# A change to a kernel

A Trainium2 kernel in raw Bass. Each change is traced through the code before it is run; then its result is given, and at the end why.

## The inputs

From the reference program:

~~~python
D_MODEL = 1024
BATCH = 1
SEQ = 512
DEPTH = 2
CHUNK = 64
N_MIXERS = 2
S5_GROUP = 16
S5_GROUPS = D_MODEL // S5_GROUP
S5_STATE = 64
S5_DT_MIN = 0.001
S5_DT_MAX = 0.1
S5_LAMBDA_RE_MAX = -1e-4
DA_HEADS = 8
DA_HEAD_DIM = D_MODEL // DA_HEADS // 2
DA_V_DIM = 2 * DA_HEAD_DIM
ROPE_THETA = 10000.0
Q_BLOCK = 128
MAX_POS_OFFSET = 65536
D_FF = 2816
CONV_WIDTH = 3
EPS = 1e-6
N_S5 = (DEPTH + 1) // 2
N_DA = DEPTH // 2
kernel_name = "hybrid_s5_diffattn_convffn_block"
~~~

The reference program's inputs, by name, type and shape:

~~~text
x: float32 [1, 512, 1024]
c: float32 [1, 1024]
positions: int32 [1, 512]
ada_w: float32 [2, 1024, 6144]
ada_b: float32 [2, 6144]
norm_g: float32 [2, 4, 1024]
s5_a_re: float32 [1, 64, 64]
s5_a_im: float32 [1, 64, 64]
s5_log_dt: float32 [1, 64]
s5_b_re: float32 [1, 64, 64, 16]
s5_b_im: float32 [1, 64, 64, 16]
s5_c_re: float32 [1, 64, 16, 64]
s5_c_im: float32 [1, 64, 16, 64]
s5_d: float32 [1, 1024]
s5_w_glu: float32 [1, 1024, 2048]
da_w_qkv: float32 [1, 1024, 3072]
da_w_o: float32 [1, 1024, 1024]
da_lq1: float32 [1, 64]
da_lk1: float32 [1, 64]
da_lq2: float32 [1, 64]
da_lk2: float32 [1, 64]
da_subln_g: float32 [1, 128]
ffn_w_in: float32 [2, 1024, 5632]
ffn_conv_w: float32 [2, 3, 5632]
ffn_conv_b: float32 [2, 5632]
ffn_w_out: float32 [2, 2816, 1024]
~~~

## The kernel

This version passes the check below. Parts that the changes do not touch are left out, as marked.

~~~python
import math
from contextlib import ExitStack
from functools import partial
import numpy as np
import concourse.bass as bass
from concourse import mybir
F32 = mybir.dt.float32
F32R = mybir.dt.float32r
I32 = mybir.dt.int32
ALU = mybir.AluOpType
ACT = mybir.ActivationFunctionType
AXX = mybir.AxisListType.X
P = 128
D = 1024
SEQ = 512
KT = D // P
# ... lines 17 to 20 left out
CG = 16
GROUPS = D // CG
PAIRS = GROUPS // 2
BL = 8
NB = SEQ // BL
OCTS = 4
PO = PAIRS // OCTS
LAM_MAX = -1e-4
HEADS = 8
HD = 64
# ... lines 31 to 53 left out
def build(nc, a, out_t):
    ctx = ExitStack()
    with ctx:
# ... lines 57 to 66 left out
        def sem(name):
            return ctx.enter_context(nc.semaphore(name))
# ... lines 69 to 88 left out
        rot_c = at("rot_c", [P, PAIRS, NB], F32, x_at)
        rot_s = at("rot_s", [P, PAIRS, NB], F32, x_at + PAIRS * NB * 4)
        lb_re = at("lb_re", [P, PAIRS, BL, CG], F32, h_at)
        lb_im = at("lb_im", [P, PAIRS, BL, CG], F32, h_at + PAIRS * BL * CG * 4)
        o = big_at
        u = at("u", [P, GROUPS, NB], F32, o); o += GROUPS * NB * 4
        cl_re = at("cl_re", [P, PAIRS, BL + 1, CG], F32, o); o += PAIRS * (BL + 1) * CG * 4
        cl_im = at("cl_im", [P, PAIRS, BL + 1, CG], F32, o); o += PAIRS * (BL + 1) * CG * 4
        toep, kpad, bd = [], None, []
        for i in range(2):
            toep.append(at(f"toep{i}", [P, 2 * PO, BL * CG], F32, o))
            if i == 0:
                bd = [at("bd_re", [P, PAIRS, 2 * CG], F32, o),
                      at("bd_im", [P, PAIRS, 2 * CG], F32, o + PAIRS * 2 * CG * 4)]
            else:
                kpad = at("kpad", [P, KT, (2 * BL - 1) * CG], F32, o)
            o += 2 * PO * BL * CG * 4
        pw_re = at("pw_re", [P, BL + 1, PAIRS], F32, o)
        pw_im = at("pw_im", [P, BL + 1, PAIRS], F32, o + (BL + 1) * PAIRS * 4)
        v_re = at("v_re", [P, PO * NB], F32, o); o += PO * NB * 4
        v_ni = at("v_ni", [P, PO * NB], F32, o); o += PO * NB * 4
        bc_par = at("bc_par", [P, 4, PAIRS, CG], F32, o)
        hx = []
        for i in range(2):
            hx.append(at(f"hx{i}", [P, 2, PO, NB + 1], F32, o)); o += 2 * PO * (NB + 1) * 4
        bb = at("bb", [P, 2, PAIRS, CG], F32, o)
        z = at("z", [P, BL, PO, CG], F32, o); o += BL * PO * CG * 4
        decay = at("decay", [P, PO, NB], F32, o); o += PO * NB * 4
        sel16 = at("sel16", [P, BL, CG], F32, o); o += P * 4
# ... lines 118 to 134 left out
        ca = sb("ca", [P, 2, SEQ])
        cb = sb("cb", [P, 2, SEQ])
        sq = sb("sq", [P, 2, SEQ])
        ssum = sb("ssum", [P, SEQ])
        qk_raw, o_sb = ca, sq[:, 1, :]
        s5_at = place(2 * SEQ * 4)
        s5s = at("s5s", [P, 32, PAIRS], F32, s5_at)
# ... lines 142 to 152 left out
        dskip = sb("dskip", [P, KT])
        col = sb("col", [P, 8])
        nwt = sb("nwt", [P, 4, NB])
        stat = sb("stat", [P, 48])
        gmask = sb("gmask", [P, BL])
# ... lines 158 to 160 left out
        psum = ctx.enter_context(nc.psum_tensor("psum", [P, 8, 512], F32))
        krows = nc.dram_tensor("toeplitz_rows", [D, (2 * BL - 1) * CG], F32).ap()
        raw_landed = [sem("raw_landed0"), sem("raw_landed1")]
        split_hi, split_lo, unit_done = sem("split_hi"), sem("split_lo"), sem("unit_done")
        ada_landed = [sem("ada_landed0"), sem("ada_landed1")]
        ada_used, ada_added, acc_clear = sem("ada_used"), sem("ada_added"), sem("acc_clear")
        par_in, small_in, u_in, x_in, bc_in = (sem("par_in"), sem("small_in"), sem("u_in"),
                                               sem("x_in"), sem("bc_in"))
# ... lines 169 to 181 stand in the diff
        kzero = sem("kzero")
        toep_in = [sem("toep_in0"), sem("toep_in1")]
        usq_ready, usq_added, usum_ready, uvar_psum = (sem("usq_ready"), sem("usq_added"),
# ... lines 185 to 191 stand in the diff
        sq_ready, sq_added, sq_summed, diag_ready, rs_psum = (
            sem("sq_ready"), sem("sq_added"), sem("sq_summed"), sem("diag_ready"), sem("rs_psum"))
        x_dve, x_pool, gated, t_ready, h_aff, h_hi, h_lo_dve, h_lo_pool = (
            sem("x_dve"), sem("x_pool"), sem("gated"), sem("t_ready"), sem("h_aff"), sem("h_hi"),
# ... lines 196 to 217 left out
        def wait(eng, s, n):
            if isinstance(n, int) and n <= 0:
                return
            eng.wait_ge(s, n)
# ... lines 222 to 240 left out
            else:
                eng.wait_ge(x_dve, (KT - len(POOL_X)) * r + f + 1 - n)
        def wait_low(eng, r, f):
            eng.wait_ge(h_lo_pool if f % 2 else h_lo_dve, KT // 2 * r + f // 2 + 1)
# ... lines 245 to 250 stand in the diff
            sp.dma_start(s5s[:, 0:3, :], a["s5_par"]).then_inc(par_in, 16)
            sp.dma_start(bc_par[:], a["s5_bc"]).then_inc(bc_in, 16)
            sp.dma_start(u[:], a["x_blocks"].rearrange("p (g b) -> p g b", g=GROUPS)).then_inc(u_in, 16)
            def load_ada0(n):
                wait(sp, ada_used, n - 1)
# ... lines 256 to 270 stand in the diff
            for n in range(2):
# ... lines 272 to 278 stand in the diff
                sp.dma_start(raw[:, s, :], a["units"][n]).then_inc(raw_landed[s], 16)
            def load_ada(m, s):
                wait(sp, ada_added, m - 1)
                sp.dma_start(ada_ring[:, s, :], a["ada_w"][m + N_ADA_PE]).then_inc(ada_landed[s], 16)
            sp.wait_ge(y5_psum, OCTS)
# ... lines 284 to 293 left out
            pairs(sp, 0, N_GLU + 10, load_both)
            pairs(sp, N_GLU + 14, U_V + 2, load_unit)
            sp.wait_ge(unit_done, U_V)
            sp.dma_start(pos_i[:], a["positions"].partition_broadcast(P)).then_inc(pos_in, 16)
            sp.dma_start(lam_par[:], a["lam_par"].partition_broadcast(P)).then_inc(lam_in, 16)
            pairs(sp, U_V + 2, U_QK + 4, load_unit)
            def swap(h, s, half):
                sp.wait_ge(raw_copied, 2 * h + 2)
                if not isinstance(h, int) or h >= 1:
                    sp.wait_ge(qk_ready, 2 * h)
                for q in range(4):
                    sp.dma_start(qk_sw[32 * (q ^ 1):32 * (q ^ 1) + 32, :, :],
# ... lines 306 to 311 left out
            for f in range(KT):
                wait_x(sp, 3, f)
                sp.dma_start(out_t[P * f:P * (f + 1), :], x[:, f, :]).then_inc(out_stored, 16)
            sp.wait_ge(out_stored, 16 * KT)
        @block.gpsimd
        def _(pool):
            steps = [0]
            def link(ins):
                steps[0] += 1
                ins.then_inc(pool_step, 1)
                pool.wait_ge(pool_step, steps[0])
# ... lines 323 to 327 left out
            nc.gpsimd.memset(rot_c[:, :, 0], 1.0).then_inc(rot_init, 1)
            nc.gpsimd.memset(rot_s[:, :, 0], 0.0).then_inc(rot_init, 1)
            for q in range(8):
                pool.wait_ge(usq_ready, q + 1)
                if q == 0:
                    nc.gpsimd.tensor_copy(ssum[:], sq[:, 0, :]).then_inc(usq_added, 1)
                else:
                    pool.wait_ge(usq_added, q)
                    nc.gpsimd.tensor_tensor(ssum[:], ssum[:], sq[:, q % 2, :], ALU.add).then_inc(usq_added, 1)
            pool.wait_ge(pw_ready, 1)
            pool.wait_ge(bb_ready, 1)
            ta = cb[:, 0, :].rearrange("p (g c) -> p g c", c=CG)
# ... lines 340 to 355 stand in the diff
            while m < NB:
                n = min(m, NB - 1 - m)
                t = cb[:, :, :].rearrange("p a s -> p (a s)")[:, 0:PAIRS * n].rearrange("p (g b) -> p g b", b=n)
                em_c = rot_c[:, :, m:m + 1].broadcast_to([P, PAIRS, n])
                em_s = rot_s[:, :, m:m + 1].broadcast_to([P, PAIRS, n])
                oc, os = rot_c[:, :, m + 1:m + 1 + n], rot_s[:, :, m + 1:m + 1 + n]
                ic, is_ = rot_c[:, :, 1:1 + n], rot_s[:, :, 1:1 + n]
                if n > 0:
                    link(nc.gpsimd.tensor_tensor(oc, ic, em_c, ALU.mult))
                    link(nc.gpsimd.tensor_tensor(t, is_, em_s, ALU.mult))
                    link(nc.gpsimd.tensor_tensor(oc, oc, t, ALU.subtract))
                    link(nc.gpsimd.tensor_tensor(os, ic, em_s, ALU.mult))
                    link(nc.gpsimd.tensor_tensor(t, is_, em_c, ALU.mult))
# ... lines 369 to 374 stand in the diff
                    pool.wait_ge(sq_ready, q + 1)
                    if f == 0:
                        wait(pool, sq_summed, n_summed(stat_))
                        nc.gpsimd.tensor_copy(ssum[:], sq[:, q % 2, :]).then_inc(sq_added, 1)
                    else:
                        pool.wait_ge(sq_added, n_added(stat_) + f)
                        nc.gpsimd.tensor_tensor(ssum[:], ssum[:], sq[:, q % 2, :], ALU.add).then_inc(sq_added, 1)
# ... lines 382 to 385 left out
            def h_low(k):
                for f in range(1, KT, 2):
                    pool.wait_ge(h_hi, KT * k + f + 1)
                    nc.gpsimd.tensor_tensor(hlo[:, f, :], cb[:, f // 2 % 2, :], hhi[:, f, :].bitcast(F32),
                                            ALU.subtract).then_inc(h_lo_pool, 1)
            def ffn_low(layer, lo=0, hi=JT):
                def body(j, s, half):
                    pool.wait_ge(gelu_done, j + (layer * JT + 1))
                    pool.wait_ge(conv_done, 2 * j + (2 * layer * JT + 2))
                    nc.gpsimd.tensor_tensor(ca[:, s, :], ca[:, s, :], cb[:, s, :], ALU.mult).then_inc(g_ready, 1)
                    pool.wait_ge(g_hi, j + (layer * JT + 1))
                    nc.gpsimd.tensor_tensor(glo[:, j, :], ca[:, s, :], ghi[:, j, :].bitcast(F32),
                                            ALU.subtract).then_inc(g_lo, 1)
                pairs(pool, lo, hi, body)
            pool.wait_ge(zt_psum, OCTS)
# ... lines 401 to 431 left out
            def o_low(h, s):
                pool.wait_ge(ot_hi, h + 1)
                nc.gpsimd.tensor_tensor(olo[:, h, :], cb[:, s, :], ohi[:, h, :].bitcast(F32),
                                        ALU.subtract).then_inc(ot_lo, 1)
# ... lines 436 to 454 left out
        def _(act):
            A = nc.scalar.activation
            for i, (dst, name) in enumerate(((cond[:, 0, :], "c_cols"), (ada_b[:], "ada_b"),
                                             (norm_g[:], "norm_g"), (dskip[:], "d_cols"),
                                             (convp[:], "conv_par"), (sub_g[:], "sub_g"),
                                             (rope_c[:], "rope_c"))):
                act.dma_start(dst, a[name]).then_inc(small_in, 16)
            act.wait_ge(par_in, 16)
            A(s5s[:, 3, :], s5s[:, 2, :], ACT.Tanh, scale=1.0 / 16).then_inc(tanh_ready, 1)
            act.wait_ge(small_in, 16 * 7)
            A(cond[:, 1, :], cond[:, 0, :], ACT.Silu).then_inc(cond_ready, 1)
            act.wait_ge(u_in, 16)
            uf = u[:, :, :].rearrange("p g b -> p (g b)")
            for q in range(8):
                wait(act, usq_added, q - 1)
                A(sq[:, q % 2, :], uf[:, SEQ * q:SEQ * (q + 1)], ACT.Square).then_inc(usq_ready, 1)
            act.wait_ge(tanh_arg, 1)
# ... lines 472 to 486 stand in the diff
                    act.wait_ge(unit_done, n - 1)
                A(whi[:, s, :], raw[:, s, :], ACT.Copy).then_inc(split_hi, 1)
            def z_steps(piece):
                act.wait_ge(y5_psum, piece + 1)
                wait(act, zt_psum, piece)
                for b in range(2):
                    A(z[:, :, 4 * b:4 * b + 4, :].rearrange("p t g c -> p g t c"),
                      psum[:, 4 + b, :].rearrange("p (g t c) -> p g t c", g=4, t=BL),
                      ACT.Gelu_apprx_tanh).then_inc(z_ready, 1)
            def zt_steps(piece):
                for b in range(2):
                    act.wait_ge(zt_psum, piece + 1)
                    for g2 in range(2):
                        dst = hhi[:, 2 * piece + g2, :].rearrange("p (b t) -> p t b", t=BL)
                        src = psum[:, 2 + b, :].rearrange("p (t g b) -> p g t b", t=4, g=2)
                        ins = A(dst[:, 4 * b:4 * b + 4, :], src[:, g2], ACT.Copy)
                    ins.then_inc(zt_hi, 1)
            for piece in range(OCTS):
                z_steps(piece)
                zt_steps(piece)
            act.wait_ge(in_psum, OCTS)
            for n in range(2):
                split_high(n, n, 0)
            def square(stat_, f, src):
# ... lines 511 to 517 left out
                A(sq[:, q % 2, :], src, ACT.Square).then_inc(sq_ready, 1)
            def glu(i, s, half, last=False):
# ... lines 520 to 522 left out
                A(ca[:, s, :], psum[:, 2 * s + 1, :], ACT.Sigmoid).then_inc(sig_ready, 1)
# ... lines 524 to 528 left out
                A(sq[:, s, :], y_glu[:, i, :], ACT.Square).then_inc(sq_ready, 1)
# ... lines 530 to 536 left out
            def next_input(r):
# ... lines 538 to 540 left out
                layer, c0 = shift_col(r)
                for f in range(KT):
# ... lines 543 to 549 left out
                    A(hhi[:, f, :], ca[:, f % 2, :], ACT.Identity, bias=shift).then_inc(h_hi, 1)
            def ffn(layer):
                n0, g0 = U_FIN[layer], layer * JT
                def body(j, s, half):
# ... lines 554 to 556 left out
                    for i, dst in enumerate((ca, cb)):
                        A(dst[:, s, :], psum[:, 2 * s + i, :], ACT.Identity,
                          scale=convp[:, layer, j, i, 2:3], bias=convp[:, layer, j, i, 3:4]).then_inc(tap2, 1)
                    split_high(j + (n0 + 2), s, half + n0 // 2 + 1)
                    act.wait_ge(conv_done, 2 * j + (2 * g0 + 1))
                    A(ca[:, s, :], ca[:, s, :], ACT.Gelu_apprx_tanh).then_inc(gelu_done, 1)
                    act.wait_ge(g_ready, j + (g0 + 1))
                    A(ghi[:, j, :], ca[:, s, :], ACT.Copy).then_inc(g_hi, 1)
# ... lines 565 to 586 left out
            A(sinb[:], sinb[:], ACT.Sin).then_inc(rope_sin, 1)
            A(cosb[:], cosb[:], ACT.Sin).then_inc(rope_sin, 1)
            act.wait_ge(lam_arg, 1)
            A(col[:, 3:5], col[:, 1:3], ACT.Exp).then_inc(lam_exp, 1)
            for m in range(1, N_V):
                split_high(n + m + 2, m % 2, (n + m + 2) // 2)
            def copy_projections(h, s):
# ... lines 594 to 597 left out
                for i in range(2):
                    A(qk_raw[:, i, :], psum[:, 2 * s + i, :], ACT.Copy,
                      scale=HD ** -0.5 if i == 0 else 1.0).then_inc(raw_copied, 1)
# ... lines 601 to 607 left out
            def out_copy(h, s):
                act.wait_ge(ot_psum, h + 1)
                act.wait_ge(ot_lo, h + 1)
                A(cb[:, s, :], psum[:, 6, :], ACT.Copy, scale=sub_g[:, 0:1]).then_inc(ot_copied, 1)
            def out_high(h, s):
                act.wait_ge(ot_copied, h + 1)
                A(ohi[:, h, :], cb[:, s, :], ACT.Copy).then_inc(ot_hi, 1)
            def exps(h, qt):
# ... lines 616 to 619 left out
                for c in range(2):
                    ins = A(prob[:, pb, c, 0:width], psum[:, 4 + c, 0:width], ACT.Exp,
                            bias=stat[:, 8 * pb + 2 + c:8 * pb + 3 + c],
                            accum_out=stat[:, 8 * pb + 4 + c:8 * pb + 5 + c])
                    ins.then_inc(exp_done, 1)
            def turned(h, qt):
# ... lines 626 to 629 left out
                A(att_t[:, pb, 0:width], psum[:, 6, 0:width], ACT.Copy).then_inc(attt_copied, 1)
            def copy_output(h):
# ... lines 632 to 634 left out
                A(sq[:, 0, :], psum[:, 7, :], ACT.Square).then_inc(osq_done, 1)
                A(o_sb, psum[:, 7, :], ACT.Copy).then_inc(o_copied, 1)
# ... lines 637 to 685 left out
        def _(dve):
            steps = [0]
            TT, TS, STT = nc.vector.tensor_tensor, nc.vector.tensor_scalar, nc.vector.scalar_tensor_tensor
            def count(ins):
                steps[0] += 1
                return ins.then_inc(dve_step, 1)
            def here():
                dve.wait_ge(dve_step, steps[0])
            def link(ins):
                count(ins)
                here()
            def signal(s):
                here()
                dve.sem_inc(s, 1)
            def rsqrt(dst, src, scale, lk):
                w = dst.shape[1]
                v, t = nwt[:, 0, 0:w], nwt[:, 1, 0:w]
                lk(TS(v, src, scale, EPS, ALU.mult, ALU.add))
                lk(TS(t.bitcast(I32), v.bitcast(I32), 1, None, ALU.logical_shift_right))
                lk(TS(dst.bitcast(I32), t.bitcast(I32), -1.0, RSQRT_MAGIC, ALU.mult, ALU.add))
                for i in range(3):
                    lk(TT(t, dst, dst, ALU.mult))
                    lk(STT(t, t, -0.5, v, ALU.mult, ALU.mult))
                    lk(STT(dst, t, 1.5, dst, ALU.add, ALU.mult))
            def reduced(dst_sin, dst_cos, ang, t, lk):
# ... lines 711 to 715 left out
                lk(TS(dst_sin, dst_sin, PI_CLAMP, -PI_CLAMP, ALU.min, ALU.max))
                lk(STT(dst_cos, dst_sin, -1.0, dst_sin, ALU.mult, ALU.max))
                lk(TS(dst_cos, dst_cos, -1.0, math.pi / 2, ALU.mult, ALU.add))
            dve.wait_ge(ident_ready, 1)
# ... lines 720 to 725 stand in the diff
            nc.vector.memset(kpad[:, :, 0:(BL - 1) * CG], 0.0).then_inc(kzero, 1)
            S = [s5s[:, i, :] for i in range(32)]
            a_re, a_im = S[0], S[1]
            dt, lam_re, dre, dim_ = S[4], S[5], S[6], S[7]
# ... lines 730 to 739 left out
            link(TS(lam_re, a_re, LAM_MAX, None, ALU.min))
            TT(dre, lam_re, dt, ALU.mult).then_inc(tanh_arg, 1)
            link(TT(dim_, a_im, dt, ALU.mult))
            link(TS(S[27], dim_, float(BL), None, ALU.mult))
# ... lines 744 to 749 stand in the diff
            link(TT(S[18], mag, mag, ALU.mult))
            link(TT(S[18], S[18], S[18], ALU.mult))
            link(TT(S[18], S[18], S[18], ALU.mult))
            dve.wait_ge(sine_ready, 1)
            count(nc.vector.memset(pw_re[:, 0, :], 1.0))
            count(nc.vector.memset(pw_im[:, 0, :], 0.0))
            count(TT(pw_re[:, 1, :], mag, S[14], ALU.mult))
            link(TT(pw_im[:, 1, :], mag, S[13], ALU.mult))
            dve.wait_ge(rot_init, 2)
            nc.vector.tensor_copy(rot_s[:, :, 1], S[15]).then_inc(rot_copy, 1)
            dve.wait_ge(rot_copy, 1)
            nc.vector.tensor_copy(rot_c[:, :, 1], S[16]).then_inc(rot_first, 1)
            for m in (1, 2, 4):
                def over(v):
                    return v.broadcast_to([P, m, PAIRS])
                qr, qi = over(pw_re[:, m:m + 1, :]), over(pw_im[:, m:m + 1, :])
                pr, pi = pw_re[:, 1:1 + m, :], pw_im[:, 1:1 + m, :]
                nr, ni = pw_re[:, m + 1:2 * m + 1, :], pw_im[:, m + 1:2 * m + 1, :]
                ta, tb = s5s[:, 20:20 + m, :], s5s[:, 24:24 + m, :]
                count(TT(nr, pr, qr, ALU.mult))
                count(TT(ta, pi, qi, ALU.mult))
                count(TT(ni, pr, qi, ALU.mult))
                link(TT(tb, pi, qr, ALU.mult))
                count(TT(nr, nr, ta, ALU.subtract))
                link(TT(ni, ni, tb, ALU.add))
            f_re, f_im = S[20], S[21]
            count(TT(t0, lam_re, lam_re, ALU.mult))
# ... lines 777 to 779 left out
            link(TS(t1, pw_re[:, 1, :], -1.0, None, ALU.add))
            count(TT(f_re, t1, lam_re, ALU.mult))
            link(TT(t2, pw_im[:, 1, :], a_im, ALU.mult))
            link(TT(f_re, f_re, t2, ALU.add))
            count(TT(f_re, f_re, t0, ALU.mult))
            count(TT(f_im, pw_im[:, 1, :], lam_re, ALU.mult))
            link(TT(t2, t1, a_im, ALU.mult))
            link(TT(f_im, f_im, t2, ALU.subtract))
            link(TT(f_im, f_im, t0, ALU.mult))
            signal(pw_ready)
            def over_c(v):
                return v.unsqueeze(2).broadcast_to([P, PAIRS, CG])
            ta = ca[:, 0, :].rearrange("p (g c) -> p g c", c=CG)
            tb = ca[:, 1, :].rearrange("p (g c) -> p g c", c=CG)
            def complex_rows(dr, di, pr, pi, vr, vi, done=None):
                count(TT(dr, pr, vr, ALU.mult))
                count(TT(ta, pi, vi, ALU.mult))
                count(TT(di, pr, vi, ALU.mult))
                link(TT(tb, pi, vr, ALU.mult))
                count(TT(dr, dr, ta, ALU.subtract))
                link(TT(di, di, tb, ALU.add))
            dve.wait_ge(bc_in, 16)
            complex_rows(bb[:, 0], bb[:, 1], over_c(f_re), over_c(f_im), bc_par[:, 0], bc_par[:, 1])
            for g2 in range(2):
                rows = slice(64 * g2, 64 * g2 + 64)
                cols = slice(CG * g2, CG * g2 + CG)
                nc.vector.tensor_copy(bd[0][rows, :, cols], bb[rows, 0]).then_inc(bd_ready, 1)
# ... lines 807 to 834 stand in the diff
                    link(TT(modt[:, layer, c], psum[:, 7, 48 * layer + KT * ch:48 * layer + KT * ch + KT],
                            ada_b[:, layer, c], ALU.add))
                for ch in chunks:
                    sub, kind = ch // 3, ch % 3
                    c = slice(KT * ch, KT * ch + KT)
                    if kind == 1:
                        link(STT(pre_a[:, 2 * layer + sub, :], modt[:, layer, c], 1.0,
                                 norm_g[:, layer, 2 * sub, :], ALU.add, ALU.mult))
                    if kind == 2:
                        link(TT(gate[:, 2 * layer + sub, :], modt[:, layer, c],
                                norm_g[:, layer, 2 * sub + 1, :], ALU.mult))
            dve.wait_ge(ada_used, N_ADA_PE)
            modulation(0, (0, 1))
            um = ca[:, 0, 0:2 * GROUPS].rearrange("p (a t g) -> p a t g", a=2, t=KT)
# ... lines 849 to 866 stand in the diff
            W = PO * NB
            def flat(v):
                return v.rearrange("p g b -> p (g b)")
            def split_low(n, s, half):
                dve.wait_ge(split_hi, n + 1)
                TT(wlo[:, s, :], raw[:, s, :], whi[:, s, :].bitcast(F32), ALU.subtract).then_inc(split_lo, 1)
            def zt_low(piece):
                for b in range(2):
                    dve.wait_ge(zt_hi, 2 * piece + b + 1)
                    for g2 in range(2):
                        src = psum[:, 2 + b, :].rearrange("p (t g b) -> p g t b", t=4, g=2)[:, g2]
                        dst = hlo[:, 2 * piece + g2, :].rearrange("p (b t) -> p t b", t=BL)
                        hi = hhi[:, 2 * piece + g2, :].bitcast(F32).rearrange("p (b t) -> p t b", t=BL)
                        ins = TT(dst[:, 4 * b:4 * b + 4, :], src, hi[:, 4 * b:4 * b + 4, :], ALU.subtract)
                    ins.then_inc(zt_lo, 1)
            for piece in range(OCTS):
                g = slice(PO * piece, PO * piece + PO)
                rc, rs = rot_c[:, g, :], rot_s[:, g, :]
                here()
                link(nc.vector.tensor_copy(decay[:], S[18][:, g].unsqueeze(2).broadcast_to([P, PO, NB])))
                count(nc.vector.memset(decay[:, :, 0], 0.0))
                dve.wait_ge(in_psum, piece + 1)
                ire = psum[:, 0, :].rearrange("p (g b) -> p g b", g=PO)
                iim = psum[:, 1, :].rearrange("p (g b) -> p g b", g=PO)
                vr = v_re[:].rearrange("p (g b) -> p g b", g=PO)
# ... lines 892 to 897 stand in the diff
                TT(t_b, iim, rc, ALU.mult).then_inc(in_read, 1)
                dve.wait_ge(in_read, piece + 1)
                here()
                count(TT(vr, vr, t_a, ALU.add))
# ... lines 902 to 921 stand in the diff
            def ada_step(m, e, k, slot):
                dve.wait_ge(ada_landed[e], 16 * k[1])
                wait(dve, ada_added, m)
# ... lines 925 to 931 left out
            def glu(i, s, half, ada=True):
                dve.wait_ge(sig_ready, i + 1)
                TT(y_glu[:, i, :], psum[:, 2 * s, :], ca[:, s, :], ALU.mult).then_inc(y_ready, 1)
# ... lines 935 to 943 left out
            def spread_rsqrt(stat_):
                dve.wait_ge(sq_summed, n_summed(stat_ + 1))
                rsqrt(stat[:, 16:16 + QT], psum[:, 4, 0:QT], 1.0, link)
                TT(diag[:], ident[:].unsqueeze(1).broadcast_to([P, QT, P]),
                   stat[:, 16:16 + QT].unsqueeze(2).broadcast_to([P, QT, P]), ALU.mult).then_inc(diag_ready, 1)
# ... lines 949 to 970 left out
            def pre_norm(r):
                spread_rsqrt(2 * r + 1)
                layer, c0 = shift_col(r)
                def low(f):
                    dve.wait_ge(h_hi, KT * r + f + 1)
                    STT(hlo[:, f, :], ca[:, f % 2, :], modt[:, layer, c0 + f:c0 + f + 1],
                        hhi[:, f, :].bitcast(F32), ALU.add, ALU.subtract).then_inc(h_lo_dve, 1)
# ... lines 978 to 1047 left out
            nc.vector.tensor_reduce(col[:, 1:3], lp, AXX, ALU.add).then_inc(lam_arg, 1)
# ... lines 1049 to 1076 left out
            def head_norm(h):
# ... lines 1078 to 1099 left out
                TT(on[:], o_sb.rearrange("p (t e) -> p t e", t=QT),
                   d.unsqueeze(2).broadcast_to([P, QT, P]), ALU.mult).then_inc(on_ready, 1)
# ... lines 1102 to 1151 left out
        def _(pe):
            M = nc.tensor.matmul
            def ada_unit(n, s):
                pe.wait_ge(ada_landed[s], 16 * (n // 2) + 16)
                for f in range(2):
                    for k in range(KT):
                        ins = M(psum[:, 7, 2 * n + f:2 * n + f + 1],
# ... lines 1159 to 1161 left out
            def reduce_acc(slot, col0):
                for f in range(THIRD):
                    ins = M(psum[:, 7, col0 + f:col0 + f + 1], ada_acc[:, slot, P * f:P * f + P],
                            ones[:, 0:1], start=True, stop=True)
                ins.then_inc(mod_psum, 1)
            pe.wait_ge(cond_ready, 1)
            for n in range(N_ADA_PE):
                ada_unit(n, n % 2)
                if n == 3:
# ... lines 1171 to 1190 stand in the diff
                for q in range(4):
# ... lines 1192 to 1197 stand in the diff
                wait(pe, in_read, piece)
                for i, inb in enumerate((inb_re, inb_im)):
                    for j in range(PO):
                        for g2 in range(2):
                            gp = PO * piece + j
                            ins = M(psum[64 * g2:64 * g2 + 64, i, NB * j:NB * j + NB],
                                    inb[:, gp, 64 * g2:64 * g2 + 64], u[:, 2 * gp + g2, :],
                                    start=True, stop=True)
                ins.then_inc(in_psum, 1)
# ... lines 1207 to 1213 stand in the diff
                        rows = slice(64 * g2, 64 * g2 + 64)
                        out = psum[rows, 4 + j // 4, P * (j % 4):P * (j % 4) + P]
                        M(out, u[:, 2 * gp + g2, :], toep[piece % 2][:, 2 * j + g2, :], start=True,
                          stop=False, skip_group_check=True)
                        for i, cl in enumerate((cl_re, cl_im)):
                            ins = M(out, hx[piece % 2][rows, i, j, 0:NB],
                                    cl[rows, gp, 1:, :].rearrange("p k c -> p (k c)"), start=False,
                                    stop=(i == 1), skip_group_check=True)
                ins.then_inc(y5_psum, 1)
            def back(piece):
                pe.wait_ge(z_ready, 2 * piece + 2)
                wait(pe, zt_lo, 2 * piece)
                for t in range(BL):
                    ins = nc.tensor.transpose(psum[:, 2 + t // 4, P * (t % 4):P * (t % 4) + P],
# ... lines 1228 to 1238 stand in the diff
                out = psum[:, 2 * s + half, :]
                M(out, whi[:, s, w], hi[:, k, :], start=(k == 0), stop=False)
                M(out, whi[:, s, w], lo[:, k, :], start=False, stop=False)
                return M(out, wlo[:, s, w], hi[:, k, :], start=False, stop=(k == KT - 1))
# ... lines 1243 to 1257 left out
            pe.wait_ge(zt_lo, 2 * OCTS)
# ... lines 1259 to 1261 left out
            def statistic(stat_):
                tiles = [ssum[:]] if pooled(stat_) else []
# ... lines 1264 to 1330 left out
            for m in range(N_V):
                s = m % 2
                pe.wait_ge(split_lo, U_V + m + 1)
                wait(pe, v_copied, 2 * (m - 1))
# ... lines 1335 to 1337 left out
                for t, k in order:
# ... lines 1339 to 1343 left out
                    M(out, hhi[:, k, tok], whi[:, s, w], start=(k == 0 and t % 2 == 0), stop=False,
                      skip_group_check=True)
                    M(out, hlo[:, k, tok], whi[:, s, w], start=False, stop=False, skip_group_check=True)
                    ins = M(out, hhi[:, k, tok], wlo[:, s, w], start=False, stop=(k == KT - 1),
                            skip_group_check=True)
# ... lines 1349 to 1522 left out
~~~

## The check

Each version is built for the chip and then run in the instruction-level simulator with its race detector on. The run must end, and the outputs must be finite and agree with the reference within bounds. A version can fail by a data race, a semaphore race, a deadlock, NaN or inf, wrong values, a read of memory that it has not written, or a refusal by the build. The simulator fills memory that was never written with NaN and refuses most reads of bytes that still belong to an earlier tile. The race detector takes semaphore waits and drains, with what follows from them, as order. Queue order serves between TensorE's matmuls and transposes, except in the row-tile case below; on another engine it does not order a compute instruction's write after an earlier compute instruction's read, whatever the distance. It also counts as data races, when nothing orders them, two engines on one PSUM bank and 32-partition quadrant, reads included; two matmuls from different row tiles of one tiling mode into one bank and quadrant; and two Pool instructions in which different Q7 cores both read or both write the same 16 partitions, the cores being counted from each operand's start partition. A wait on an engine's compute instruction covers its earlier compute instructions. Most reads of SBUF or PSUM bytes last written under another tensor's name are refused, padding included.

## Change 1, to the kernel above

~~~diff
--- before.py
+++ after.py
@@ -169,13 +169,16 @@
         pos_in, lam_in = sem("pos_in"), sem("lam_in")
         out_stored = sem("out_stored")
         dve_step, act_step, pool_step = sem("dve_step"), sem("act_step"), sem("pool_step")
+        sel_ready = sem("sel_ready")
         ident_ready, const_ready, cond_ready = (sem("ident_ready"), sem("const_ready"),
                                                 sem("cond_ready"))
         tanh_ready, sine_arg, sine_ready = sem("tanh_ready"), sem("sine_arg"), sem("sine_ready")
         tanh_arg = sem("tanh_arg")
-        pw_ready, bb_ready, bd_ready, cl_ready = (sem("pw_ready"), sem("bb_ready"),
-                                                  sem("bd_ready"), sem("cl_ready"))
-        lb_ready, rot_ready = sem("lb_ready"), sem("rot_ready")
+        pw_ready, bb_ready, bd_ready = sem("pw_ready"), sem("bb_ready"), sem("bd_ready")
+        lb_dve, lb_pool, cl_dve, cl_pool, row0_ready, rot_ready = (
+            sem("lb_dve"), sem("lb_pool"), sem("cl_dve"), sem("cl_pool"), sem("row0_ready"),
+            sem("rot_ready"))
+        u_normed, uab_ready = sem("u_normed"), sem("uab_ready")
         inb_psum, inb_ready = sem("inb_psum"), sem("inb_ready")
         k_psum, k_copied, k_ready, k_stored = (sem("k_psum"), sem("k_copied"), sem("k_ready"),
                                                sem("k_stored"))
@@ -185,7 +188,8 @@
                                                        sem("usum_ready"), sem("uvar_psum"))
         mod_psum, mod_ready = sem("mod_psum"), sem("mod_ready")
         umod_rhs, umod_psum, u_ready = sem("umod_rhs"), sem("umod_psum"), sem("u_ready")
-        in_psum, in_read, hx_ready = sem("in_psum"), sem("in_read"), sem("hx_ready")
+        in_psum, in_read, hx_re, hx_im, scanned = (sem("in_psum"), sem("in_read"), sem("hx_re"),
+                                                   sem("hx_im"), sem("scanned"))
         y5_psum, z_ready, zt_psum, zt_hi, zt_lo = (sem("y5_psum"), sem("z_ready"),
                                                    sem("zt_psum"), sem("zt_hi"), sem("zt_lo"))
         sig_ready, y_ready = sem("sig_ready"), sem("y_ready")
@@ -245,6 +249,7 @@
         def shift_col(r):
             layer, ffn = (r + 1) // 2, (r + 1) % 2
             return layer, 24 * ffn
+        POOL_LB, POOL_CL = (6, 7), (7, 8)
         block = ctx.enter_context(nc.Block())
         @block.sync
         def _(sp):
@@ -256,15 +261,17 @@
                 sp.dma_start(ada0_raw[:, n % 2, :], a["ada_w"][n]).then_inc(ada_landed[n % 2], 16)
             for n in range(N_ADA_PE):
                 load_ada0(n)
-            sp.wait_ge(k_ready, 1)
-            sp.dma_start(krows.rearrange("(t p) k -> p t k", p=P), kpad[:]).then_inc(k_stored, 16)
-            sp.wait_ge(k_stored, 16)
+            kt = krows.rearrange("(t p) k -> p t k", p=P)
+            for b in range(2):
+                sp.wait_ge(k_ready, b + 1)
+                sp.dma_start(kt[:, 4 * b:4 * b + 4, :], kpad[:, 4 * b:4 * b + 4, :]).then_inc(k_stored, 16)
             def load_toeplitz(piece):
                 wait(sp, y5_psum, piece - 1)
                 for s in range(BL):
                     src = krows[2 * PO * CG * piece:2 * PO * CG * (piece + 1), CG * s:CG * s + BL * CG]
                     sp.dma_start(toep[piece % 2][CG * s:CG * (s + 1), :, :],
                                  src.rearrange("(g c) k -> c g k", c=CG)).then_inc(toep_in[piece % 2], 16)
+            sp.wait_ge(k_stored, 32)
             load_toeplitz(0)
             load_toeplitz(1)
             sp.wait_ge(ada_used, N_ADA_PE)
@@ -272,7 +279,8 @@
                 sp.dma_start(raw[:, n, :], a["units"][n]).then_inc(raw_landed[n], 16)
             for piece in range(2, OCTS):
                 load_toeplitz(piece)
-            sp.wait_ge(hx_ready, OCTS)
+            sp.wait_ge(hx_re, OCTS)
+            sp.wait_ge(hx_im, OCTS)
             sp.dma_start(x[:], a["x_t"].rearrange("(t p) s -> p t s", p=P)).then_inc(x_in, 16)
             def load_unit(n, s, half):
                 sp.wait_ge(split_lo, n - 1)
@@ -340,16 +348,20 @@
             tb = cb[:, 1, :].rearrange("p (g c) -> p g c", c=CG)
             def over_c(v):
                 return v.unsqueeze(2).broadcast_to([P, PAIRS, CG])
-            for s in range(BL):
+            n_rows = {}
+            def complex_rows(dr, di, pr, pi, vr, vi, done):
+                nc.gpsimd.tensor_tensor(dr, pr, vr, ALU.mult).then_inc(pool_step, 1)
+                nc.gpsimd.tensor_tensor(ta, pi, vi, ALU.mult).then_inc(pool_step, 1)
+                nc.gpsimd.tensor_tensor(di, pr, vi, ALU.mult).then_inc(pool_step, 1)
+                steps[0] += 3
+                link(nc.gpsimd.tensor_tensor(tb, pi, vr, ALU.mult))
+                nc.gpsimd.tensor_tensor(dr, dr, ta, ALU.subtract).then_inc(done, 1)
+                nc.gpsimd.tensor_tensor(di, di, tb, ALU.add).then_inc(done, 1)
+                n_rows[done] = n_rows.get(done, 0) + 2
+                pool.wait_ge(done, n_rows[done])
+            for s in POOL_LB:
                 pr, pi = over_c(pw_re[:, s, :]), over_c(pw_im[:, s, :])
-                nc.gpsimd.tensor_tensor(lb_re[:, :, s, :], pr, bb[:, 0], ALU.mult).then_inc(pool_step, 1)
-                nc.gpsimd.tensor_tensor(ta, pi, bb[:, 1], ALU.mult).then_inc(pool_step, 1)
-                nc.gpsimd.tensor_tensor(lb_im[:, :, s, :], pr, bb[:, 1], ALU.mult).then_inc(pool_step, 1)
-                steps[0] += 3
-                link(nc.gpsimd.tensor_tensor(tb, pi, bb[:, 0], ALU.mult))
-                nc.gpsimd.tensor_tensor(lb_re[:, :, s, :], lb_re[:, :, s, :], ta, ALU.subtract).then_inc(lb_ready, 1)
-                nc.gpsimd.tensor_tensor(lb_im[:, :, s, :], lb_im[:, :, s, :], tb, ALU.add).then_inc(lb_ready, 1)
-                pool.wait_ge(lb_ready, 2 * s + 2)
+                complex_rows(lb_re[:, :, s, :], lb_im[:, :, s, :], pr, pi, bb[:, 0], bb[:, 1], lb_pool)
             pool.wait_ge(rot_first, 1)
             pool.wait_ge(rot_init, 2)
             m = 1
@@ -369,6 +381,32 @@
                     link(nc.gpsimd.tensor_tensor(os, os, t, ALU.add))
                 m *= 2
             nc.gpsimd.memset(col[:, 7:8], 0.0).then_inc(rot_ready, 1)
+            for k in POOL_CL:
+                complex_rows(cl_re[:, :, k, :], cl_im[:, :, k, :], over_c(pw_re[:, k, :]),
+                             over_c(pw_im[:, k, :]), bc_par[:, 2], bc_par[:, 3], cl_pool)
+            pool.wait_ge(small_in, 16 * 7)
+            pool.wait_ge(sel_ready, 1)
+            tk = cb[:, 0, 0:KT * CG].rearrange("p (t c) -> p t c", c=CG)
+            link(nc.gpsimd.tensor_tensor(tk, sel16[:, 0:1, :].broadcast_to([P, KT, CG]),
+                                         dskip[:].unsqueeze(2).broadcast_to([P, KT, CG]), ALU.mult))
+            for b in range(2):
+                pool.wait_ge(k_copied, b + 1)
+                k0 = kpad[:, 4 * b:4 * b + 4, (BL - 1) * CG:BL * CG]
+                nc.gpsimd.tensor_tensor(k0, k0, tk[:, 4 * b:4 * b + 4, :], ALU.add).then_inc(k_ready, 1)
+            pool.wait_ge(k_ready, 2)
+            for piece in range(OCTS):
+                pool.wait_ge(scanned, piece + 1)
+                wait(pool, y5_psum, piece - 1)
+                g = slice(PO * piece, PO * piece + PO)
+                vr = v_re[:].rearrange("p (g b) -> p g b", g=PO)[:, :, 0:NB - 1]
+                vn = v_ni[:].rearrange("p (g b) -> p g b", g=PO)[:, :, 0:NB - 1]
+                t = cb[:, 1, :].rearrange("p (g b) -> p g b", g=PO)[:, :, 0:NB - 1]
+                hn = hx[piece % 2][:, 1, :, 1:NB]
+                nc.gpsimd.tensor_tensor(hn, vn, rot_c[:, g, 0:NB - 1], ALU.mult).then_inc(pool_step, 1)
+                steps[0] += 1
+                link(nc.gpsimd.tensor_tensor(t, vr, rot_s[:, g, 0:NB - 1], ALU.mult))
+                nc.gpsimd.tensor_tensor(hn, hn, t, ALU.subtract).then_inc(hx_im, 1)
+                pool.wait_ge(hx_im, piece + 1)
             def add_squares(stat_):
                 for f in range(pooled(stat_)):
                     q = KT * stat_ + f
@@ -472,15 +510,32 @@
             A(s5s[:, 8, :], s5s[:, 6, :], ACT.Tanh, scale=0.5).then_inc(tanh_ready, 1)
             act.wait_ge(sine_arg, 1)
             A(s5s[:, 13:17, :], s5s[:, 9:13, :], ACT.Sin).then_inc(sine_ready, 1)
-            act.wait_ge(k_psum, 1)
-            act.wait_ge(kzero, 1)
-            for b in range(2):
-                A(kpad[:, 4 * b:4 * b + 4, (BL - 1) * CG:],
-                  psum[:, 4 + b, :].rearrange("p (t k) -> p t k", t=4), ACT.Copy).then_inc(k_copied, 1)
+            act.wait_ge(bc_in, 16)
+            for i, cl in enumerate((cl_re, cl_im)):
+                A(cl[:, :, 0, :], bc_par[:, 2 + i], ACT.Copy).then_inc(row0_ready, 1)
+            act.wait_ge(bb_ready, 1)
+            for i, lb in enumerate((lb_re, lb_im)):
+                A(lb[:, :, 0, :], bb[:, i], ACT.Copy).then_inc(row0_ready, 1)
             for t in range(16):
                 act.wait_ge(inb_psum, t + 1)
                 dst = (inb_re if t < 8 else inb_im)[:, 4 * (t % 8):4 * (t % 8) + 4, :]
                 A(dst, psum[:, 2 + t % 2, :].rearrange("p (g k) -> p g k", g=4), ACT.Copy).then_inc(inb_ready, 1)
+            act.wait_ge(umod_psum, 1)
+            uab = s5s[:, 22:26, :].rearrange("p a g -> p (a g)")
+            A(uab, psum[:, 6, NB:NB + 2 * GROUPS], ACT.Copy).then_inc(uab_ready, 1)
+            act.wait_ge(uab_ready, 1)
+            for piece in range(OCTS):
+                act.wait_ge(u_normed, piece + 1)
+                for g in range(2 * PO * piece, 2 * PO * (piece + 1)):
+                    ins = A(u[:, g, :], u[:, g, :], ACT.Identity, scale=uab[:, g:g + 1],
+                            bias=uab[:, GROUPS + g:GROUPS + g + 1])
+                ins.then_inc(u_ready, 1)
+                if piece == 1:
+                    act.wait_ge(kzero, 1)
+                    for b in range(2):
+                        act.wait_ge(k_psum, b + 1)
+                        A(kpad[:, 4 * b:4 * b + 4, (BL - 1) * CG:],
+                          psum[:, 4 + b, :].rearrange("p (t k) -> p t k", t=4), ACT.Copy).then_inc(k_copied, 1)
             def split_high(n, s, half):
                 act.wait_ge(raw_landed[s], 16 * half + 16)
                 if not isinstance(n, int) or n >= 2:
@@ -720,6 +775,7 @@
             link(nc.vector.tensor_reduce(sel16[:, 0, :], ident[:].rearrange("p (b c) -> p c b", c=CG), AXX, ALU.add))
             link(nc.vector.tensor_copy(sel16[:, 1:, :], sel16[:, 0:1, :].broadcast_to([P, BL - 1, CG])))
             link(nc.vector.tensor_reduce(gmask[:], ident[:].rearrange("p (b c) -> p b c", c=CG), AXX, ALU.add))
+            signal(sel_ready)
             count(TS(blk16[:], gmask[:].unsqueeze(2).broadcast_to([P, KT, CG]), 1.0 / D, None, ALU.mult))
             count(nc.vector.memset(bd[0][:], 0.0))
             count(nc.vector.memset(bd[1][:], 0.0))
@@ -744,6 +800,9 @@
             reduced(S[9], S[10], dim_, t0, link)
             reduced(S[11], S[12], S[27], t0, link)
             signal(sine_arg)
+            dve.wait_ge(usq_added, 8)
+            us = nwt[:, 2, :]
+            nc.vector.tensor_reduce(us, ssum[:].rearrange("p (g b) -> p b g", g=8), AXX, ALU.add).then_inc(usum_ready, 1)
             dve.wait_ge(tanh_ready, 2)
             mag = S[17]
             exp_from_tanh(mag, S[8])
@@ -807,28 +866,11 @@
                 TS(bd[1][rows, :, cols], bb[rows, 1], -1.0, None, ALU.mult).then_inc(bd_ready, 1)
             dve.wait_ge(bd_ready, 4)
             signal(bb_ready)
-            dve.wait_ge(usq_added, 8)
-            us = nwt[:, 2, :]
-            nc.vector.tensor_reduce(us, ssum[:].rearrange("p (g b) -> p b g", g=8), AXX, ALU.add).then_inc(usum_ready, 1)
-            dve.wait_ge(uvar_psum, 1)
-            urs = nwt[:, 3, :]
-            rsqrt(urs, psum[:, 6, 0:NB], 1.0, link)
-            G = 2 * PO
-            for piece in range(OCTS):
-                g = slice(G * piece, G * piece + G)
-                count(TT(u[:, g, :], u[:, g, :], urs.unsqueeze(1).broadcast_to([P, G, NB]), ALU.mult))
-            for k in range(BL + 1):
-                complex_rows(cl_re[:, :, k, :], cl_im[:, :, k, :], over_c(pw_re[:, k, :]),
-                             over_c(pw_im[:, k, :]), bc_par[:, 2], bc_par[:, 3])
-                if k == BL - 1:
-                    signal(cl_ready)
-            dve.wait_ge(k_copied, 2)
-            dve.wait_ge(small_in, 16 * 7)
-            tk = ca[:, 0, 0:KT * CG].rearrange("p (t c) -> p t c", c=CG)
-            link(TT(tk, sel16[:, 0:1, :].broadcast_to([P, KT, CG]),
-                    dskip[:].unsqueeze(2).broadcast_to([P, KT, CG]), ALU.mult))
-            k0 = kpad[:, :, (BL - 1) * CG:BL * CG]
-            TT(k0, k0, tk, ALU.add).then_inc(k_ready, 1)
+            for s in range(1, BL):
+                if s not in POOL_LB:
+                    complex_rows(lb_re[:, :, s, :], lb_im[:, :, s, :], over_c(pw_re[:, s, :]),
+                                 over_c(pw_im[:, s, :]), bb[:, 0], bb[:, 1])
+            signal(lb_dve)
             def modulation(layer, chunks):
                 for ch in chunks:
                     c = slice(KT * ch, KT * ch + KT)
@@ -849,18 +891,22 @@
             for i, v in enumerate((pre_a[:, 0, :], modt[:, 0, 0:KT])):
                 TT(um[:, i], v.unsqueeze(2).broadcast_to([P, KT, BL]),
                    gmask[:].unsqueeze(1).broadcast_to([P, KT, BL]), ALU.mult).then_inc(umod_rhs, 1)
-            dve.wait_ge(umod_psum, 1)
-            here()
+            dve.wait_ge(uvar_psum, 1)
+            urs = nwt[:, 3, :]
+            rsqrt(urs, psum[:, 6, 0:NB], 1.0, link)
+            G = 2 * PO
             for piece in range(OCTS):
                 g = slice(G * piece, G * piece + G)
-                for i, op in enumerate((ALU.mult, ALU.add)):
-                    c0 = NB + GROUPS * i + G * piece
-                    ins = TT(u[:, g, :], u[:, g, :],
-                             psum[:, 6, c0:c0 + G].unsqueeze(2).broadcast_to([P, G, NB]), op)
-                    if i == 0:
-                        link(ins)
-                    else:
-                        ins.then_inc(u_ready, 1)
+                TT(u[:, g, :], u[:, g, :], urs.unsqueeze(1).broadcast_to([P, G, NB]),
+                   ALU.mult).then_inc(u_normed, 1)
+            dve.wait_ge(umod_psum, 1)
+            for k in range(1, BL + 1):
+                if k not in POOL_CL:
+                    complex_rows(cl_re[:, :, k, :], cl_im[:, :, k, :], over_c(pw_re[:, k, :]),
+                                 over_c(pw_im[:, k, :]), bc_par[:, 2], bc_par[:, 3])
+            signal(cl_dve)
+            dve.wait_ge(cl_pool, 2 * len(POOL_CL))
+            dve.wait_ge(row0_ready, 4)
             for i in range(2):
                 count(nc.vector.memset(hx[i][:, :, :, 0], 0.0))
             dve.wait_ge(rot_ready, 1)
@@ -892,6 +938,7 @@
                 vn = v_ni[:].rearrange("p (g b) -> p g b", g=PO)
                 t_a = ca[:, 0, :].rearrange("p (g b) -> p g b", g=PO)
                 t_b = ca[:, 1, :].rearrange("p (g b) -> p g b", g=PO)
+                wait(dve, hx_im, piece)
                 count(TT(vr, ire, rc, ALU.mult))
                 count(TT(t_a, iim, rs, ALU.mult))
                 count(TT(vn, ire, rs, ALU.mult))
@@ -902,20 +949,17 @@
                 link(TT(vn, vn, t_b, ALU.subtract))
                 count(nc.vector.tensor_tensor_scan(v_re[:], flat(decay[:]), v_re[:], 0.0, ALU.mult, ALU.add))
                 link(nc.vector.tensor_tensor_scan(v_ni[:], flat(decay[:]), v_ni[:], 0.0, ALU.mult, ALU.add))
+                signal(scanned)
                 wait(dve, y5_psum, piece - 1)
                 n1 = NB - 1
-                hr, hn = hx[piece % 2][:, 0, :, 1:NB], hx[piece % 2][:, 1, :, 1:NB]
-                vr1, vn1, rc1, rs1 = vr[:, :, 0:n1], vn[:, :, 0:n1], rc[:, :, 0:n1], rs[:, :, 0:n1]
-                ta1, tb1 = t_a[:, :, 0:n1], t_b[:, :, 0:n1]
-                count(TT(hr, vr1, rc1, ALU.mult))
-                count(TT(ta1, vn1, rs1, ALU.mult))
-                count(TT(hn, vn1, rc1, ALU.mult))
-                link(TT(tb1, vr1, rs1, ALU.mult))
-                link(TT(hr, hr, ta1, ALU.add))
-                TT(hn, hn, tb1, ALU.subtract).then_inc(hx_ready, 1)
-                dve.wait_ge(hx_ready, piece + 1)
-                if piece >= 1:
-                    zt_low(piece - 1)
+                hr, ta1 = hx[piece % 2][:, 0, :, 1:NB], t_a[:, :, 0:n1]
+                count(TT(hr, vr[:, :, 0:n1], rc[:, :, 0:n1], ALU.mult))
+                link(TT(ta1, vn[:, :, 0:n1], rs[:, :, 0:n1], ALU.mult))
+                TT(hr, hr, ta1, ALU.add).then_inc(hx_re, 1)
+                dve.wait_ge(hx_re, piece + 1)
+                if piece >= 2:
+                    zt_low(piece - 2)
+            zt_low(OCTS - 2)
             zt_low(OCTS - 1)
             for n in range(2):
                 split_low(n, n, 0)
@@ -1171,20 +1215,9 @@
                     pe.wait_ge(usum_ready, 1)
                     M(psum[:, 6, 0:NB], blk16[:].rearrange("p g c -> p (g c)"), nwt[:, 2, :],
                       start=True, stop=True).then_inc(uvar_psum, 1)
-            pe.wait_ge(cl_ready, 1)
-            pe.wait_ge(bd_ready, 4)
-            for t in range(KT):
-                for q in range(4):
-                    gp = 4 * t + q
-                    out = psum[32 * q:32 * q + 32, 4 + t // 4, P * (t % 4):P * (t % 4) + P]
-                    for i, cl in enumerate((cl_re, cl_im)):
-                        ins = M(out, bd[i][:, gp, :], cl[:, gp, 0:BL, :].rearrange("p k c -> p (k c)"),
-                                start=(i == 0), stop=(i == 1), skip_group_check=True)
-            ins.then_inc(k_psum, 1)
-            pe.wait_ge(umod_rhs, 2)
-            M(psum[:, 6, NB:NB + 2 * GROUPS], sel16[:].rearrange("p t c -> p (t c)"),
-              ca[:, 0, 0:2 * GROUPS], start=True, stop=True).then_inc(umod_psum, 1)
-            pe.wait_ge(lb_ready, 2 * BL)
+            pe.wait_ge(lb_pool, 2 * len(POOL_LB))
+            pe.wait_ge(lb_dve, 1)
+            pe.wait_ge(row0_ready, 4)
             for t in range(16):
                 wait(pe, inb_ready, t - 1)
                 lb = lb_re if t < 8 else lb_im
@@ -1192,6 +1225,10 @@
                     ins = nc.tensor.transpose(psum[:, 2 + t % 2, P * q:P * q + P],
                                               lb[:, 4 * (t % 8) + q].rearrange("p t c -> p (t c)"), ident[:])
                 ins.then_inc(inb_psum, 1)
+                if t == 2:
+                    pe.wait_ge(umod_rhs, 2)
+                    M(psum[:, 6, NB:NB + 2 * GROUPS], sel16[:].rearrange("p t c -> p (t c)"),
+                      ca[:, 0, 0:2 * GROUPS], start=True, stop=True).then_inc(umod_psum, 1)
             pe.wait_ge(inb_ready, 16)
             def inputs(piece):
                 pe.wait_ge(u_ready, piece + 1)
@@ -1207,7 +1244,10 @@
             def outputs(piece):
                 pe.wait_ge(toep_in[piece % 2], 16 * BL * (piece // 2 + 1))
                 wait(pe, z_ready, 2 * piece)
-                pe.wait_ge(hx_ready, piece + 1)
+                pe.wait_ge(hx_re, piece + 1)
+                pe.wait_ge(hx_im, piece + 1)
+                if piece == 0:
+                    pe.wait_ge(k_copied, 2)
                 for j in range(PO):
                     gp = PO * piece + j
                     for g2 in range(2):
@@ -1228,11 +1268,24 @@
                                               z[:, t].rearrange("p g c -> p (g c)"), ident[:])
                 ins.then_inc(zt_psum, 1)
             inputs(0)
+            pe.wait_ge(cl_dve, 1)
+            pe.wait_ge(cl_pool, 2 * len(POOL_CL))
+            for t in range(KT):
+                for q in range(4):
+                    gp = 4 * t + q
+                    out = psum[32 * q:32 * q + 32, 4 + t // 4, P * (t % 4):P * (t % 4) + P]
+                    for i, cl in enumerate((cl_re, cl_im)):
+                        ins = M(out, bd[i][:, gp, :], cl[:, gp, 0:BL, :].rearrange("p k c -> p (k c)"),
+                                start=(i == 0), stop=(i == 1), skip_group_check=True)
+                if t % 4 == 3:
+                    ins.then_inc(k_psum, 1)
             for piece in range(OCTS):
                 if piece + 1 < OCTS:
                     inputs(piece + 1)
+                if piece:
+                    back(piece - 1)
                 outputs(piece)
-                back(piece)
+            back(OCTS - 1)
             def gemm_step(s, step, hi, lo, n_cols=None):
                 half, k = divmod(step, KT)
                 w = slice(P * step, P * step + P)
~~~

### Trace

1. The hunks in order.
- Semaphores: sel_ready, lb_dve/lb_pool, cl_dve/cl_pool, row0_ready, u_normed, uab_ready, hx_re/hx_im and scanned appear. cl_ready, lb_ready and hx_ready go.
- POOL_LB = (6, 7) and POOL_CL = (7, 8) are set.
- SP: kpad is stored in two halves, with k_stored waited at 32. The x load waits hx_re and hx_im.
- Pool: computes lb rows 6, 7 and cl rows 7, 8, the `tk` add into kpad, and the imaginary half of hx.
- ACT: row 0 of cl and lb, the uab copy from bank 6, the affine of u, and the later kpad copy.
- DVE: sel_ready, the earlier reduction into `us`, lb rows 1–5, `um` ahead of the rsqrt, u_normed, cl rows 1–6, and the split hx.
- PE: lb transposes come first, with the umod matmul at t == 2 (bank 6). The k matmuls (banks 4, 5) follow inputs(0), and back lags one piece.

2. Row coverage. lb: ACT row 0, DVE 1–5, Pool 6, 7, which is all eight. cl: ACT row 0, DVE 1–6, Pool 7, 8, which is all nine. PE waits `lb_pool` 4, `lb_dve` 1, `row0_ready` 4 before the transposes. Before the k matmuls it waits `cl_dve` 1 and `cl_pool` 4. Each row has a covering wait.

3. Pool temporaries. Could ta and tb in cb be rewritten while still read? `pool.wait_ge(done, n_rows[done])` ends each call; the values are lb_pool 2, 4 and cl_pool 2, 4. The link before the subtract covers the first three products. `tk` in cb[:, 0] follows those waits, and its own write is linked before the two adds. Every operand starts at partition 0, so the core split is the same in each instruction.

4. kpad and the toeplitz buffers. toep0 is 16·128·4 = 8192 bytes, exactly bd_re plus bd_im. kpad is 8·240·4 = 7680 bytes inside toep1. load_toeplitz(0) overwrites bd after k_stored 32, which needs k_ready 2, then k_copied 2, then k_psum 2, hence the last bd matmul. load_toeplitz(1) also follows both stores, so kpad is no longer being read. Two DMAs share k_stored, but only the full 32 is waited on, so a partial mixture cannot satisfy it.

5. bc_par lies under hx0 and hx1 (4160 bytes each, bc_par 8192). The hx memset comes after DVE's own linked cl rows, `cl_pool` 4 and `row0_ready` 4, which are all its readers. bb lies under z; ACT writes z after y5_psum, and PE reached that only past lb_dve, lb_pool and row0_ready. pw lies under v_re and v_ni, and DVE writes v only after cl_pool 4.

6. The split hx. Pool reads v_re and v_ni after `scanned` piece+1. DVE rewrites them in the next piece after `wait(dve, hx_im, piece)`: values 0 (skipped), 1, 2, 3. Pool rewrites hx[piece % 2] after y5_psum piece-1, so piece 2 waits for outputs(0) and piece 3 for outputs(1). PE waits hx_re and hx_im at piece+1. Ordered throughout.

7. Does the lagged back deadlock? PE at piece 1 runs inputs(2), back(0), outputs(1). At piece 2 back(1) needs zt_lo 2, which is zt_low(0), run by DVE at its piece 2. That needs in_psum 3 (issued at PE piece 1) and y5_psum 1, both earlier. back(2) needs zt_lo 4 from zt_low(1) at DVE piece 3, needing in_psum 4 and y5_psum 2. back(3) needs zt_lo 6 from the call after the loop. No cycle. On ACT, the kpad copy at piece 1 waits k_psum, which PE reaches after inputs(0) with only u_ready 1, so that does not close a cycle either.

8. The moved `us` reduction. DVE waits usq_added 8 before tanh_ready 2. The ACT squares precede `act.wait_ge(tanh_arg, 1)`, and Pool's adds precede its pw_ready wait, so neither depends on later DVE work. nwt row 2 is not rewritten by rsqrt, which uses rows 0, 1 and 3.

9. Bank 6. Before the scan pieces two matmuls write it: `M(psum[:, 6, 0:NB], ...)` for the variance and `M(psum[:, 6, NB:NB + 2 * GROUPS], ...)` for umod, both over 128 partitions. DVE reads the first in `rsqrt(urs, psum[:, 6, 0:NB], 1.0, link)`. Previously that rsqrt, fully linked, stood before the `um` products whose `umod_rhs` releases the second matmul; that wait therefore also protected the read. Now the DVE order is: um products inc umod_rhs to 2, then `dve.wait_ge(uvar_psum, 1)`, then the rsqrt. Is there another order between that read and the umod write?

10. PE before the umod matmul waits lb_pool 4, lb_dve 1, row0_ready 4, inb_ready 1 (t = 2), and umod_rhs 2. lb_dve is signalled before modulation, hence before the rsqrt. The inb copies on ACT wait only inb_psum, and ACT has met no u_normed wait yet. Pool's lb rows depend on pw and bb. None of these follows the rsqrt. In the other direction, DVE's `dve.wait_ge(umod_psum, 1)` stands after the rsqrt and the four u_normed products, so the read does not wait for the matmul. uvar_psum covers only the first matmul.

11. So a PE write to columns 64–191 of bank 6 and a DVE read of columns 0–63 of the same bank, on all four quadrants, are unordered. Disjoint columns do not help: the Trainium skill's PSUM page states that a different address in the same bank and quadrant still collides and that guarding must go by bank and quadrant. The timing is also close: the same umod_rhs increment releases PE while the read is DVE's next engine instruction.

12. A second form in the same place: ACT copies `psum[:, 6, NB:NB + 2 * GROUPS]` after umod_psum, also unordered with the rsqrt read. Two readers on different engines count as well.

13. Remaining buffers. `um` in ca[:, 0] is read by the umod matmul; DVE's next ca write is in cl complex_rows, after umod_psum. uab occupies s5s rows 22–25, 4·32 = 128 values; ACT writes them after umod_psum, which follows DVE's scratch use through umod_rhs. Banks 4 and 5 are held until `k_copied` 2 before outputs(0), and the k copies wait k_psum 1 then 2, one bank each.

14. Weighing. Aliases, counts and waiting chains hold. The fault is the rsqrt moved after the umod_rhs increments, which leaves DVE's bank 6 read unordered with the PE write and the ACT read. It exists on every schedule as a missing order, and is met before the scan pieces. The forecast is a data race reported on PSUM bank 6.

Verdict before the run: it fails with a data race (chance of passing: 5 in 100).

### Result

The version failed with a data race.

~~~text
PsumBankConflict: PSUM bank conflict (core 0): PE WRITE(psum) and the earlier DVE READ(psum) both use PSUM bank 6, partitions 0-31, and nothing orders them: the earlier instruction is DVE instruction #125 and engine PE is only synchronized with DVE instructions through #124.
Prior Instruction I-2514 : DVE TensorScalarPtr wait:S[uvar_psum]>=1 out=[dt.float32@nwt_119_set:[[256, 128], [1, 64]]] in=[dt.float32@psum_set+3072:[[4096, 128], [1, 64]], 1, 0.000001] op0=AluOpType.mult reverse0=False op1=AluOpType.add reverse1=False apply_transpose=False is_tensor_scalar_addr=False is_scalar_tensor_tensor=False is_tensor_tensor_scan=False negate_second_output=False  update:S[dve_step]++1
Current Instruction I-4851 :  PE Matmult wait:S[umod_rhs]>=2 out=[dt.float32@psum_set+3136:[[4096, 128], [1, 128]]] in=[dt.float32@ca_101_set:[[1024, 128], [1, 128]], dt.float32@sel16_86_set:[[128, 128], [1, 128]]] start_tensor_calc=True stop_tensor_calc=True tile_size=(128, 128) tile_position=(0, 0)  update:S[umod_psum]++1
~~~

## Trying a fix

Steps 9 to 11 found this fault. The earlier instruction, DVE #125 (I-2514), is the first `rsqrt` step reading columns 0–63 of bank 6; I-4851 is the umod matmul on PE, whose `umod_rhs` wait reaches DVE only through #124. A repair must finish that read before `umod_rhs` is raised.

~~~diff
--- before.py
+++ after.py
@@ -889,10 +889,10 @@
             modulation(0, (0, 1))
             um = ca[:, 0, 0:2 * GROUPS].rearrange("p (a t g) -> p a t g", a=2, t=KT)
+            dve.wait_ge(uvar_psum, 1)
+            urs = nwt[:, 3, :]
+            rsqrt(urs, psum[:, 6, 0:NB], 1.0, link)
             for i, v in enumerate((pre_a[:, 0, :], modt[:, 0, 0:KT])):
                 TT(um[:, i], v.unsqueeze(2).broadcast_to([P, KT, BL]),
                    gmask[:].unsqueeze(1).broadcast_to([P, KT, BL]), ALU.mult).then_inc(umod_rhs, 1)
-            dve.wait_ge(uvar_psum, 1)
-            urs = nwt[:, 3, :]
-            rsqrt(urs, psum[:, 6, 0:NB], 1.0, link)
             G = 2 * PO
             for piece in range(OCTS):
~~~

The linked `rsqrt` now ends before either `um` product, so `umod_rhs` 2 orders the PE write after the read, and `umod_psum` orders the ACT copy too. No count changes. PE issues the variance matmul inside its ada loop, before it needs `umod_rhs`, so the moved wait closes no cycle. The scratch is nwt, apart from `um` in ca. What remains is a second fault in the split scan or in left-out lines that the early stop hid. Chance of passing: 88 in 100.

The patched version passed the check.

The pass confirms that the lost order was the fault; the patched version was not run on a chip. The patch cures it. It gives up the early `um` products: the umod matmul can no longer overlap the rsqrt's later steps, which do not touch PSUM. "A repair must finish that read before `umod_rhs` is raised" is too strong: `pe.wait_ge(u_normed, 1)` before that matmul would order it too.

## Why change 1 failed

The deciding rule, in the check's text and on the Trainium skill's PSUM page, goes by bank and quadrant. In the earlier passing kernel the rsqrt stood before `modulation` and the `um` products, and its `link` waits finished the read before `umod_rhs` rose. That page reports `PSUM_COLLISION` and wrong read data on trn2 when such accesses overlap, so the fault can show on a chip; this kernel was not run on one.

The trace in hindsight. The forecast before the first run was right; steps 9 to 11 decided it. Step 5 has one false phrase: the cl rows, `cl_pool` 4 and `row0_ready` 4 as "all its readers" of bc_par. DVE's `bb` rows read `bc_par[:, 0]` and `bc_par[:, 1]` too; their `link` orders them before the memset, so nothing follows from it. Step 12's second pair, ACT's read, was not reported; the repair orders it too. The patched version's pass fits the closings of steps 3 to 8 and 13.

To carry over. When a PSUM access moves past the increment that releases another engine's access to that bank, two reads included, check what still orders the two, by bank and quadrant and not by columns. Finishing the first access before the increment may be the only guard.
